# Four-block modulated network: spatial gating, RWKV recurrence, latent attention, spatial gating

A Trainium2 kernel in Tile, and a series of changes to it. Each change is traced through the code, then its result is given.

The kernel keeps the activations `xT` in SBUF, feature-major, and passes them through four blocks: `sgu`, `rwkv`, `mla` and a second `sgu` whose outputs are stored. The weights that pass through `wparts` arrive by DMA into `raw` tiles and are split into `hi` and `lo` parts, so that TensorE products of rounded parts add up in PSUM to nearly fp32 accuracy; ScalarE and VectorE evacuate, gate and normalise. The modulation vectors `mods` come from the condition: those of the first block through matmuls in `ada_first`, spread over `sgu` by generators, the others through VectorE reductions in `ada_rest`. Each phase opens its pools in which tiles of one tag share a fixed number of slots, so, when all of them are held, a tile's first write waits until an earlier tile of that tag is released. Semaphores are generated from tile accesses, and slots of one tag are handed out in the order in which the code first writes the tiles.

## The inputs

The reference program's inputs, by name, type and shape:

~~~text
x: float32 [1, 256, 1024]
c: float32 [1, 1024]
ctx: float32 [1, 256, 1024]
c_ctx: float32 [1024]
ada_w: float32 [4, 1024, 3072]
ada_b: float32 [4, 3072]
sgu_w_in: float32 [2, 1024, 6144]
sgu_gain: float32 [2, 2048]
sgu_w_s: float32 [2, 8, 128, 128]
sgu_b_s: float32 [2, 8, 128]
sgu_w_out: float32 [2, 2048, 1024]
rwkv_mu: float32 [1, 6, 1024]
rwkv_w_in: float32 [1, 4, 1024, 1024]
rwkv_w_lora1: float32 [1, 2, 1024, 64]
rwkv_w_lora2: float32 [1, 2, 64, 1024]
rwkv_w0: float32 [1, 2, 1024]
rwkv_a_lora1: float32 [1, 2, 1024, 64]
rwkv_a_lora2: float32 [1, 2, 64, 1024]
rwkv_a0: float32 [1, 2, 1024]
rwkv_k_k: float32 [1, 1024]
rwkv_k_a: float32 [1, 1024]
rwkv_r_k: float32 [1, 16, 64]
rwkv_ln_gain: float32 [1, 1024]
rwkv_ln_bias: float32 [1, 1024]
rwkv_w_out: float32 [1, 1024, 1024]
mla_w_in: float32 [1, 1024, 3136]
mla_q_norm: float32 [1, 768]
mla_kv_norm: float32 [1, 256]
mla_w_uq: float32 [1, 768, 3072]
mla_w_ukv: float32 [1, 256, 4096]
mla_qk_gain_q: float32 [1, 192]
mla_qk_gain_k: float32 [1, 192]
mla_w_out: float32 [1, 2048, 1024]
~~~

## The kernel

This version passes the check below. Parts that the changes do not touch are left out, as marked.

~~~python
from contextlib import ExitStack
from itertools import chain as chained, islice
import numpy as np
import concourse.bass as bass
import concourse.tile as tile
from concourse import mybir
F32 = mybir.dt.float32
F32R = mybir.dt.float32r
AF = mybir.ActivationFunctionType
ALU = mybir.AluOpType
AX = mybir.AxisListType
PSUM = bass.MemoryType.PSUM
D = 1024
KD = 8
T = 512
RMS_EPS = 1e-6
def fm_tiles(w, kb, ob):
    n = w.shape[1] // (ob * 128)
    return np.ascontiguousarray(w.reshape(kb, 128, n, ob * 128).transpose(2, 1, 0, 3).reshape(n, 128, kb * ob * 128))
def tm_tiles(w, kc, nc=512):
    k, n = w.shape
    t = w.reshape(k // (128 * kc), kc, 128, n // nc, nc).transpose(3, 0, 2, 1, 4)
    return np.ascontiguousarray(t.reshape(-1, 128, kc * nc))
def cols(v):
    return v.reshape(-1, 128).T
def layout(inp):
# ... lines 27 to 48 left out
    for nm in "wa":
        o[f"rw_{nm}1"] = fm_tiles(a[f"rwkv_{nm}_lora1"][0].transpose(1, 0, 2).reshape(D, 128), 8, 1)
        o[f"rw_{nm}2"] = np.tile(a[f"rwkv_{nm}_lora2"][0].transpose(1, 0, 2), (2, 1, 1))
# ... lines 52 to 56 left out
    o["masks"] = np.tile(np.concatenate([strict, incl], 1), (2, 1))
    o["bd"] = np.kron(np.eye(2, dtype=f), np.ones((64, 64), f))
    w = a["mla_w_in"][0]
    o["ml_cq"] = fm_tiles(w[:, 0:768], 8, 1)
# ... lines 61 to 72 left out
    o["ml_vec"] = np.concatenate([cols(a["mla_q_norm"][0]), cols(a["mla_kv_norm"][0])]
                                 + [np.stack([g[0:128], np.tile(g[128:192], 2)], 1) for g in (gq, gk)], 1)
# ... lines 75 to 77 left out
    o["rope"] = np.stack([np.tile(fn(ang).astype(f).T, (4, 1)) for fn in (np.cos, np.sin)], 1)
# ... lines 79 to 85 left out
def body(tc, I, out):
    nc = tc.nc
    ctx = ExitStack()
    const = ctx.enter_context(tc.tile_pool(name="const", bufs=1))
    V, S, PE = nc.vector, nc.scalar, nc.tensor
    def ps(name, tag=None):
        tag = tag or env["ps"][0][0]
        return env["pp"].tile([128, 512], F32, tag=tag, name=name, bufs=dict(env["ps"])[tag])
    def pool(stack, name, **kw):
        return stack.enter_context(tc.tile_pool(name=name, bufs=1, reuse_waits="tile", **kw))
    def act_set(name):
        tc.keep_in_program_order(S.preload_act_table_set(name))
    def interleave(*flows):
        flows = [[0, *(f if isinstance(f, tuple) and len(f) else (f, 1000))] for f in flows]
        flows = [[d, iter(f), n] for d, f, n in flows]
        while flows:
            f = min(flows, key=lambda x: x[0] / x[2])
            f[0] += 1
            if next(f[1], flows) is flows:
                flows.remove(f)
    env = {}
    def at(name, dtype=F32, shape=(128, 512)):
        if shape[1] <= 256 and env["nb"]:
            return env["a"].tile(list(shape), dtype, tag="b", name=name, bufs=env["nb"])
        return env["a"].tile(list(shape), dtype, tag="a", name=name, bufs=env["na"])
    def small(name, shape, dtype=F32):
        return const.tile(list(shape), dtype, name=name)
    class phase:
        def __init__(self, name, na, npair, raw=3, nb=0, psum=(("ps", 8),), wn=2048, hi=2, apart=False):
            self.name, self.apart = name, apart
            self.set = {"na": na, "npair": npair, "raw": raw, "nb": nb, "ps": psum, "wn": wn, "hi": hi}
        def __enter__(self):
            self.stack = ExitStack()
            env.update(self.set)
            env["w"] = env["wh"] = pool(self.stack, "w" + self.name)
            env["s"] = None
            if self.apart:
                env["s"] = pool(self.stack, "s" + self.name, side="right")
                env["wh"] = pool(self.stack, "h" + self.name, side="right")
            env["a"] = pool(self.stack, "a" + self.name)
            env["pp"] = pool(self.stack, "p" + self.name, space=PSUM)
        def __exit__(self, *e):
            self.stack.close()
    def load(name, src, shape):
        t = const.tile(list(shape), F32, name=name)
        nc.sync.dma_start(out=t, in_=src)
        return t
    cond = load("cond", I["cond"], [128, KD, 2])
    xT = const.tile([128, KD, T], F32, name="xT")
# ... lines 135 to 139 left out
    ones = const.tile([128, 128], F32, name="ones")
    nc.gpsimd.memset(ones, 1.0)
    eps = const.tile([128, 1], F32, name="eps")
    nc.gpsimd.memset(eps, RMS_EPS)
    def wload(src, n=None):
        return next(wparts(src, n))
    def wparts(src, n=None, parts=1):
        wp, size = env["w"], env["wn"]
        n = n or size
        raw = wp.tile([128, size], F32, tag="raw", name="raw", bufs=env["raw"])
        nc.sync.dma_start(out=raw[:, :n], in_=src)
        hi = env["wh"].tile([128, size], F32R, tag="hi", name="hi", bufs=env["hi"])
        lo = env["wh"].tile([128, size], F32R, tag="lo", name="lo", bufs=env["hi"])
        for i in range(0, n, n // parts):
            sl = slice(i, i + n // parts)
            S.copy(hi[:, sl], raw[:, sl])
            (nc.gpsimd if parts > 1 and i else V).tensor_tensor(lo[:, sl], raw[:, sl], hi[:, sl], ALU.subtract)
            if parts > 1:
                yield hi, lo
        yield hi, lo
    def silu_cond():
        scp = env["a"].tile([128, KD, 32], F32, tag="scp", name="scp")
        nc.gpsimd.memset(scp, 0.0)
        th = small("th", [128, KD, 2])
        S.activation(th, cond, AF.Tanh, scale=0.5)
        V.scalar_tensor_tensor(out=th, in0=th, scalar=1.0, in1=cond, op0=ALU.add, op1=ALU.mult)
        V.tensor_scalar(scp[:, :, 0:2], th, 0.5, None, ALU.mult)
        return scp
    mods = [const.tile([128, 24, 2], F32, name=f"mod{i}") for i in range(4)]
    def ada_load(chunks):
        raws = {}
        for n in chunks:
            for q in range(4):
                raws[n, q] = env["a"].tile([128, 2, T], F32, tag="p", name="adaw", bufs=env["npair"])
                nc.sync.dma_start(out=raws[n, q].rearrange("p k c -> p (k c)"), in_=I["ada_w0"][n, :, q * 1024:q * 1024 + 1024])
        return raws
    def ada_first(chunks, raws):
        pt = ps("adaT")
        for n in chunks:
            pm = ps("adap")
            for h in range(2):
                for kk in range(4):
                    k = h * 4 + kk
                    PE.matmul(pm[32 * kk:32 * kk + 32, :], scp[:, k, :], raws[n, k // 2][:, k % 2, :],
                              start=(h == 0), stop=(h == 1), tile_position=(0, 32 * kk))
            m4 = at("m4")
            S.copy(m4, pm)
            yield
            for q in range(4):
                f = n * 4 + q
                PE.matmul(pt[:, 2 * f:2 * f + 2], m4[:, q * 128:(q + 1) * 128], sel2, start=True, stop=True)
            f = slice(n * 4, n * 4 + 4)
            for c in range(2):
                V.tensor_tensor(mods[0][:, f, c], pt[:, 0:48].rearrange("p (f c) -> p f c", c=2)[:, f, c], ada_b[:, 0, f], ALU.add)
            if n in (2, 3):
                V.tensor_scalar(mods[0][:, f, :], mods[0][:, f, :], 1.0, None, ALU.add)
    def ada_rest():
        with ExitStack() as stack:
            p = pool(stack, "ada")
            scb = p.tile([128, 2, D], F32, name="scb")
            t = p.tile([128, 2, D], F32, tag="raw", name="t", bufs=2)
            nc.sync.dma_start(out=scb, in_=I["condr"].to_broadcast([128, 2, D]))
            S.activation(t, scb, AF.Tanh, scale=0.5)
            V.scalar_tensor_tensor(out=t, in0=t, scalar=1.0, in1=scb, op0=ALU.add, op1=ALU.mult)
            V.tensor_scalar(scb, t, 0.5, None, ALU.mult)
            junk = p.tile([128, D], F32, name="junk")
            for i in range(1, 4):
                m = mods[i]
                for t in range(12):
                    raw = p.tile([128, 2, D], F32, tag="raw", name="adaw", bufs=2)
                    nc.sync.dma_start(out=raw, in_=I["ada_wT"][i - 1, t].rearrange("p (f k) -> p f k", f=2))
                    for f in range(2):
                        for c in range(2):
                            if c or (i < 3 and (i < 2 or t < 8)):
                                V.scalar_tensor_tensor(out=junk, in0=raw[:, f, :], scalar=1.0, in1=scb[:, c, :], op0=ALU.mult,
                                                       op1=ALU.mult, accum_out=m[:, t * 2 + f, c:c + 1])
                    yield
                for c in range(2):
                    n = 24 if c or i < 2 else 16 if i < 3 else 0
                    if n:
                        V.tensor_tensor(m[:, 0:n, c], m[:, 0:n, c], ada_b[:, i, 0:n], ALU.add)
                        V.tensor_scalar(m[:, 8:16, c], m[:, 8:16, c], 1.0, None, ALU.add)
    accp = pool(ctx, "acc")
    state = {"acc": accp.tile([128, T], F32, name="acc"), "sq": lambda: at("h")}
    def sq_add(k, t0, t1=T, q=slice(0, 4)):
        cut = lambda t: t[:, t0:t1] if q == slice(0, 4) else t[:, t0:t1].rearrange("p (q t) -> p q t", q=4)[:, q]
        acc, x = cut(state["acc"]), cut(xT[:, k, :])
        if k == 0:
            S.activation(acc, x, AF.Square)
        else:
            sq = cut(state["sq"]())
            S.activation(sq, x, AF.Square)
            V.tensor_tensor(acc, acc, sq, ALU.add)
    def segs(t0):
        return [(c, max(t0, 256 * c), 256 * c + 256) for c in range(2) if 256 * c + 256 > t0]
    def rsqrt_bc(dst, src, scale, bias):
        S.activation(dst, src, AF.Ln, scale=scale, bias=bias)
        return S.activation(dst, dst, AF.Exp, scale=-0.5)
    def norm_rstd(t0, r=None):
        p = ps("ssq")
        PE.matmul(p[:, t0:T], ones, state["acc"][:, t0:T], start=True, stop=True)
        r = at("rstd") if r is None else r
        rsqrt_bc(r[:, t0:T], p[:, t0:T], 1.0 / D, eps)
        return r
    def seg_rstd(c):
        p, cs = ps("ssq"), slice(c * 256, c * 256 + 256)
        PE.matmul(p[:, cs], ones, state["acc"][:, cs], start=True, stop=True)
        rsqrt_bc(state["acc"][:, cs], p[:, cs], 1.0 / D, eps)
    def norm_mod(m, t0, hs, r, ks):
        for k in ks:
            h = at("h")
            V.tensor_tensor(h[:, t0:T], xT[:, k, t0:T], r[:, t0:T], ALU.mult)
            for c, a, b in segs(t0):
                if c:
                    V.tensor_scalar(h[:, a:b], h[:, a:b], m[:, 8 + k, c:c + 1], m[:, k, c:c + 1], ALU.mult, ALU.add)
                else:
                    S.activation(h[:, a:b], h[:, a:b], AF.Identity, scale=m[:, 8 + k, c:c + 1], bias=m[:, k, c:c + 1])
            split(h[:, t0:T], hs[k][:, :, t0:T])
    def pair(name, n=T):
        return env["a"].tile([128, 2, n], F32R, tag="p" if n == T else "a", name=name, bufs=env["npair"] if n == T else env["na"])
    def split(src, x):
        S.copy(x[:, 0], src)
        V.tensor_tensor(x[:, 1], src, x[:, 0], ALU.subtract)
    def mm3(p, whi, wlo, x, start, stop):
        if x.shape[2] == 256:
            PE.matmul(p, whi, x, start=start, stop=False)
            PE.matmul(p[:, 0:256], wlo, x[:, 0], start=False, stop=stop)
        else:
            PE.matmul(p, whi, x[:, 0], start=start, stop=False)
            PE.matmul(p, whi, x[:, 1], start=False, stop=False)
            PE.matmul(p, wlo, x[:, 0], start=False, stop=stop)
    def both(p, n, name="pb"):
        t = at(name, shape=(128, n))
        S.copy(t, p[:, 0:n])
        if n == 256:
            V.tensor_tensor(t, t, p[:, 256:512], ALU.add)
        return t
    def out_proj(src, sT, m, t0, sq=True, done=None, ob=2, seam=None):
        for o in range(4 if seam else KD):
            p = ps("op")
            if o % ob == 0:
                hi, lo = wload(src[o // ob])
            for k in range(8):
                sl = slice((k * ob + o % ob) * 128, (k * ob + o % ob + 1) * 128)
                mm3(p, hi[:, sl], lo[:, sl], sT[k], k == 0, k == 7)
            if t0:
                for c in range(2):
                    V.scalar_tensor_tensor(out=xT[:, o, t0:T], in0=p[:, c * 256:c * 256 + 256], scalar=m[:, 16 + o, 1:2],
                                           in1=xT[:, o, t0:T], op0=ALU.mult, op1=ALU.add)
            else:
                for c, a, b in segs(t0):
                    V.scalar_tensor_tensor(out=xT[:, o, a:b], in0=p[:, a:b], scalar=m[:, 16 + o, c:c + 1],
                                           in1=xT[:, o, a:b], op0=ALU.mult, op1=ALU.add)
            if sq:
                sq_add(o, t0)
            if done:
                done(o)
            yield
        if seam:
            ws = [wload(src[o]) for o in (2, 3)]
            for c in range(2):
                cs = slice(c * 256, c * 256 + 256)
                for o in range(4, KD):
                    p = ps("op")
                    hi, lo = ws[o // 2 - 2]
                    for k in range(8):
                        sl = slice((k * ob + o % ob) * 128, (k * ob + o % ob + 1) * 128)
                        PE.matmul(p[:, 0:256], hi[:, sl], sT[k][:, 0, cs], start=k == 0, stop=False)
                        PE.matmul(p[:, 0:256], hi[:, sl], sT[k][:, 1, cs], start=False, stop=False)
                        PE.matmul(p[:, 0:256], lo[:, sl], sT[k][:, 0, cs], start=False, stop=k == 7)
                    V.scalar_tensor_tensor(out=xT[:, o, cs], in0=p[:, 0:256], scalar=m[:, 16 + o, c:c + 1], in1=xT[:, o, cs],
                                           op0=ALU.mult, op1=ALU.add)
                    sq_add(o, cs.start, cs.stop)
                    if (c, o) == (1, 4):
                        seam(0)
                    yield
    def sgu(j, m, t0, done=None, first=None, early=None, later=(), head=None):
        later = iter(later)
        n = T - t0
        tbs = list(range(t0 // 128, 4))
        r = norm_rstd(t0)
        head = head or wload(I[f"sgu_v{j}"][0])
        if first:
            first()
        hs = [pair("hp") for _ in range(KD)]
        norm_mod(m, t0, hs, r, range(4 if early else 8))
        ss = const.tile([128, 4, 4], F32, tag="ss", name="ss")
        v = {}
        for c in range(4):
            if c == 1:
                next(later, None)
            pv = {tb: ps("pv") for tb in tbs}
            for half in range(2):
                if c == 2:
                    next(later, None)
                if early and (c, half) == (0, 1):
                    early()
                    norm_mod(m, t0, hs, r, range(4, 8))
                whi, wlo = wload(I[f"sgu_v{j}"][c * 2 + half]) if c + half else head
                for kk in range(4):
                    k = half * 4 + kk
                    for tb in tbs:
                        sl = slice(tb * 128, tb * 128 + 128)
                        ws_ = slice(kk * 512, kk * 512 + 512)
                        PE.matmul(pv[tb], hs[k][:, 0, sl], whi[:, ws_], start=k == 0, stop=False)
                        PE.matmul(pv[tb], hs[k][:, 0, sl], wlo[:, ws_], start=False, stop=False)
                        PE.matmul(pv[tb], hs[k][:, 1, sl], whi[:, ws_], start=False, stop=k == 7)
            for tb in tbs:
                if tb % 2 == 0:
                    v2 = env["a"].tile([128, 2, T], F32, tag="p", name="v", bufs=env["npair"])
                v[c, tb] = v2[:, tb % 2, :]
                S.activation(v[c, tb], pv[tb], AF.Gelu_apprx_tanh)
                sq = at("vsq")
                S.activation(sq, v[c, tb], AF.Square, accum_out=ss[:, tb, c:c + 1])
        gain = load(f"sgu_gain{j}", I[f"sgu_gain{j}"], [128, 16])
        ws = env["a"].tile([128, 8, 128], F32, tag="ws", name="ws")
        nc.sync.dma_start(out=ws, in_=I[f"sgu_ws{j}"])
        bs = env["a"].tile([128, 8, 128], F32, tag="bs", name="bs")
        nc.sync.dma_start(out=bs, in_=I[f"sgu_bs{j}"])
        gh = const.tile([128, 16], F32, name=f"gh{j}")
        V.tensor_scalar(gh, gain, 0.5, None, ALU.mult)
        bh = bs
        V.tensor_scalar(bh, bs, 0.5, None, ALU.mult)
        rs = const.tile([128, 4], F32, tag="rs", name="rs")
        V.tensor_reduce(out=rs[:, t0 // 128:], in_=ss[:, t0 // 128:, :], op=ALU.add, axis=AX.X)
        rsqrt_bc(rs[:, t0 // 128:], rs[:, t0 // 128:], 1.0 / 2048, eps)
        for c in range(4):
            for tb in tbs:
                V.tensor_scalar(v[c, tb], v[c, tb], rs[:, tb:tb + 1], None, ALU.mult)
        sT = []
        nb = n // 128
        for g in range(8):
            pu, pz = [], []
            for nm, dst in (("u", pu), ("z", pz)):
                whi, wlo = wload(I[f"sgu_{nm}{j}"][g])
                for b in range(2):
                    p = ps("p" + nm)
                    for k in range(KD):
                        sl = slice(k * 256 + b * 128, k * 256 + b * 128 + 128)
                        mm3(p, whi[:, sl], wlo[:, sl], hs[k][:, :, t0:T], k == 0, k == 7)
                    dst.append(both(p, 256, nm) if n == 256 else p)
                if g == 4 and nm == "u":
                    interleave(op)
            for b in range(2):
                pm = ps("pm")
                for i, tb in enumerate(tbs):
                    d0 = g * 256 + b * 128
                    PE.matmul(pm[:, i * 128:(i + 1) * 128], v[d0 // 512, tb][:, d0 % 512:d0 % 512 + 128], ws[:, g, :],
                              start=True, stop=True)
                q = g * 2 + b
                tz, gu, mx = at("tz", shape=(128, n)), at("gu", shape=(128, n)), at("mx", shape=(128, n))
                S.activation(tz, pz[b], AF.Tanh, scale=0.5)
                V.scalar_tensor_tensor(out=tz, in0=tz, scalar=1.0, in1=pz[b], op0=ALU.add, op1=ALU.mult)
                S.activation(gu, pu[b], AF.Gelu_apprx_tanh)
                V.tensor_tensor(gu, gu, tz, ALU.mult)
                V.scalar_tensor_tensor(out=mx.rearrange("p (c q) -> p c q", c=nb),
                                       in0=pm[:, 0:n].rearrange("p (c q) -> p c q", c=nb), scalar=gh[:, q:q + 1],
                                       in1=bh[:, g, None, :].to_broadcast([128, nb, 128]), op0=ALU.mult, op1=ALU.add)
                V.tensor_tensor(mx, mx, gu, ALU.mult)
                s = env["s"].tile([128, 2, n], F32R, tag="s", name="s", bufs=8) if env["s"] else pair("s", n)
                split(mx, s)
                sT.append(s)
            if g % 4 == 3:
                last = g == 7
                if last and j == 0:
                    act_set("natural_log_exp_and_others")
                op = out_proj(I[f"sgu_o{j}"][4 * (g // 4):4 * (g // 4) + 4], sT, m, t0, sq=last and j == 0, done=done if last else None, seam=seg_rstd if last and j == 0 else None)
                sT = []
                if last:
                    interleave(op)
    KAPPA2 = 0.5 * float(np.exp(-0.5))
    H = [slice(0, 64), slice(64, 128)]
    def rwkv(m):
# ... lines 413 to 415 left out
        bdm = const.tile([128, 128], F32, name="bdm")
        V.tensor_scalar(bdm, bd, 1.0 / 64, None, ALU.mult)
        half = const.tile([128, 5, 8], F32, name="half")
        V.tensor_scalar(half[:, 0:4, :], vec[:, 6:10, :], 0.5, None, ALU.mult)
        V.tensor_scalar(half[:, 4, :], vec[:, 11, :], 0.5, None, ALU.mult)
        hvec = const.tile([128, 3, 8], F32, name="hvec")
        V.tensor_scalar(hvec, vec[:, 12:15, :], 0.5, None, ALU.mult)
        kab = const.tile([128, 8], F32, name="kab")
        V.tensor_scalar(kab, half[:, 4, :], -1.0, 1.0, ALU.mult, ALU.add)
        eps12 = const.tile([128, 1], F32, name="eps12")
        nc.gpsimd.memset(eps12, 1e-12)
        epsln = const.tile([128, 1], F32, name="epsln")
        nc.gpsimd.memset(epsln, 64e-5)
        lstack = ExitStack()
        dp = lstack.enter_context(tc.tile_pool(name="dram", bufs=1, space=bass.MemoryType.DRAM))
        spill = {}
        vt = [dp.tile([T, D], F32, name=f"vt{n}") for n in range(2)]
        xz = dp.tile([128, KD, T], F32, name="xz")
        vstack, hstack = ExitStack(), ExitStack()
        xp = pool(vstack, "xv", side="right")
        xv = xp.tile([128, KD, T], F32, name="xv")
        wl = xp.tile([128, T], F32, name="wl")
        al = xp.tile([128, T], F32, name="al")
        omk = const.tile([128, 8], F32, name="omk")
        V.tensor_scalar(omk, vec[:, 1, :], -1.0, 1.0, ALU.mult, ALU.add)
        hmk = const.tile([128, 8], F32, name="hmk")
        V.tensor_scalar(hmk, vec[:, 1, :], 0.5, None, ALU.mult)
        with phase("1", 5, 12, 2):
            hx = pool(hstack, "hx")
            hp, xx = [], []
            parts = [wparts(I["rw_k"][i], None, 8) for i in range(2)]
            head = {}
            rstd, ks = state["acc"], []
            def keyed(c):
                cs = slice(c * 256, c * 256 + 256)
                for k in range(KD):
                    if c == 0:
                        head.update(enumerate([next(p) for p in parts]))
                        hp.append(hx.tile([128, 2, 258], F32, tag="hp", name="hp", bufs=8))
                        nc.gpsimd.memset(hp[k][:, :, 0:258:257], 0.0)
                        xx.append(hx.tile([128, 2, 256], F32, tag="xx", name="xx", bufs=8))
                        ks.append(pair("xs"))
                    p, h, x = hp[k], hp[k][:, c, 1:257], xx[k][:, c]
                    V.tensor_tensor(h, xT[:, k, cs], rstd[:, cs], ALU.mult)
                    S.activation(h, h, AF.Identity, scale=m[:, 8 + k, c:c + 1], bias=m[:, k, c:c + 1])
                    nc.gpsimd.tensor_tensor(x, p[:, c, 0:256], p[:, c, 2:258], ALU.add)
                    t = at("xs")[:, 0:256]
                    S.activation(t, h, AF.Identity, scale=omk[:, k:k + 1])
                    V.scalar_tensor_tensor(out=t, in0=x, scalar=hmk[:, k:k + 1], in1=t, op0=ALU.mult, op1=ALU.add)
                    split(t, ks[k][:, :, cs])
            def centered():
                for k in range(KD):
                    V.scalar_tensor_tensor(out=xx[k], in0=xx[k], scalar=0.5, in1=hp[k][:, :, 1:257], op0=ALU.mult, op1=ALU.subtract)
            def lerp1(c, k, t):
                V.scalar_tensor_tensor(out=t.rearrange("p (c t) -> p c t", c=2), in0=xx[k], scalar=vec[:, c, k:k + 1],
                                       in1=hp[k][:, :, 1:257], op0=ALU.mult, op1=ALU.add)
                return t
            def lerp(c):
                res = []
                for k in range(KD):
                    x = pair("xs")
                    split(lerp1(c, k, at("xs")), x)
                    res.append(x)
                return res
            late = []
            def proj(src, ob, n, xs, evac, lag=0, first=1, head={}, seam=None):
                o = 0
                while o < n:
                    os = range(o, o + (first if o == 0 else 1))
                    w, pp = {}, {}
                    for o in os:
                        if o % ob == 0:
                            w[o // ob] = hi, lo = head.get(o // ob) or wload(src[o // ob], 1024 * ob)
                        w[o // ob] = hi, lo
                        pp[o] = ps("pj")
                    for c in range(2 if seam and o < first else 0):
                        cs = slice(c * 256, c * 256 + 256)
                        for k in range(KD):
                            if (c, k) == (0, 2):
                                seam()
                            for o in os:
                                sl = slice((k * ob + o % ob) * 128, (k * ob + o % ob + 1) * 128)
                                hi, lo = w[o // ob]
                                PE.matmul(pp[o][:, cs], hi[:, sl], xs[k][:, 0, cs], start=k == 0, stop=False)
                                PE.matmul(pp[o][:, cs], hi[:, sl], xs[k][:, 1, cs], start=False, stop=False)
                                PE.matmul(pp[o][:, cs], lo[:, sl], xs[k][:, 0, cs], start=False, stop=k == KD - 1)
                    for k in range(0 if seam and o < first else KD):
# ... lines 503 to 514 left out
            def low(nm, c, fn, dst):
                hi, lo = wload(I[f"rw_{nm}1"][0], 1024)
                p = ps("plo")
                for k in range(KD):
                    x = pair("xs")
                    split(lerp1(c, k, at("xs")), x)
                    mm3(p, hi[:, k * 128:k * 128 + 128], lo[:, k * 128:k * 128 + 128], x, k == 0, k == KD - 1)
                    yield
                S.activation(dst, p, fn)
                yield
            def mixes():
                for k in range(KD):
                    lerp1(2, k, xv[:, k, :])
                    yield
                for k in range(KD):
                    nc.sync.dma_start(out=xz[:, k, :], in_=lerp1(3, k, at("xs")))
                    yield
            def keep(nm):
                def f(o, p):
                    t = hx.tile([128, T], F32, tag="ev", name="ev", bufs=3)
                    S.copy(t, p)
                    spill[nm, o] = dp.tile([128, T], F32, name=f"{nm}{o}")
                    nc.scalar.dma_start(out=spill[nm, o], in_=t)
                    if nm == "k":
                        kk, sq = hx.tile([128, T], F32, tag="kk", name="kk", bufs=6), hx.tile([128, T], F32, tag="kk", name="kksq", bufs=6)
                        V.tensor_scalar(kk, p, vec[:, 10, o:o + 1], None, ALU.mult)
                        S.activation(sq, kk, AF.Square)
                        def normalize():
                            q = ps("kks")
                            PE.matmul(q, bd, sq, start=True, stop=True)
                            rsqrt_bc(sq, q, 1.0, eps12)
                            V.tensor_tensor(kk, kk, sq, ALU.mult)
                            spill["kk", o] = dp.tile([128, T], F32, name=f"kk{o}")
                            nc.sync.dma_start(out=spill["kk", o], in_=kk)
                        late.append(normalize)
                return f
            def second():
                seg_rstd(1)
                keyed(1)
                centered()
# ... lines 555 to 563 left out
        def st(tag, shape, bufs, dtype=F32):
            return sp.tile(list(shape), dtype, tag=tag, name=tag, bufs=bufs)
        def ct(tag, shape, bufs, dtype=F32):
            return cp.tile(list(shape), dtype, tag=tag, name=tag, bufs=bufs)
# ... lines 568 to 584 left out
        def rev(t, n):
            v = t.rearrange("p (s t) -> p s t", s=2)
            return v[:, :, ::-1] if n else v
        def seg(t):
            return t.rearrange("p (s t) -> p s t", s=2)
        two = lambda t: t.rearrange("p r t -> p (r t)")
        NF = 7
        def features(g, f):
            f["12"] = st("12", [128, 4, 8], 3)
            for pr in range(2):
# ... lines 595 to 604 left out
                def second(p, nm, n):
                    PE.matmul(p, w2[nm][0][:, n], lora[nm][:, n], start=True, stop=False)
                    PE.matmul(p, w2[nm][1][H[n]], lora[nm][H[n], n], start=False, stop=True)
                def fetch(nm, tag="f", n=NF):
                    t = st(tag, [128, T], n)
                    nc.sync.dma_start(out=t, in_=spill[nm, o])
                    return t
                ko, ro, kk = fetch("k"), fetch("r"), fetch("kk")
                kd = []
                for n in range(2):
# ... lines 615 to 628 left out
                    P = Pt[n]
# ... lines 630 to 632 left out
                    yield
                    def r4(x):
                        return rev(x, n).rearrange("p s (c t) -> p s c t", c=4)
                    for sg in range(2):
# ... lines 637 to 657 left out
                if pr == 0:
                    spill["rk", g] = dp.tile([128, 2, T], F32, name=f"rk{g}")
                nc.sync.dma_start(out=spill["rk", g][:, pr], in_=kd[0])
                yield
        def inverse(f):
            X = f["X"] = st("X", [128, 32, 64], 2)
# ... lines 664 to 699 left out
            GT = st("Tm", [128, 32, 32], 1)
# ... lines 701 to 723 left out
        def stacked(bk, h, i):
            j = 2 * (i % 4) + h
            return bk[H[h], j:j + 2, :].rearrange("p a s -> p (a s)")
# ... lines 727 to 764 left out
        def chain(g, f):
            X = f["X"]
            s0 = None
            nxt = f["first"]
            LH = [(l, h) for l in range(4) for h in range(2)]
            for i in range(8):
# ... lines 771 to 787 left out
                Z = ct("Z", [128, 4, 64], 1)
# ... lines 789 to 855 left out
        def bonus(g, c, b):
            ts = slice(c * 256, c * 256 + 256)
            v = ct("fin", [128, 2, 256], 3)
            nc.sync.dma_start(out=b, in_=spill["rk", g][:, :, ts])
            nc.sync.dma_start(out=v, in_=spill["v", g][:, :, ts])
            pb = ps("bon", "f" if g == 3 else "c")
            PE.matmul(pb, bd, two(b), start=True, stop=True)
            V.tensor_tensor(two(b), pb, two(v), ALU.mult)
            for pr in range(2):
                o = g * 2 + pr
                S.activation(b[:, pr], b[:, pr], AF.Identity, bias=hvec[:, 2, o:o + 1])
            yield
        ALL = slice(0, 4)
        def quarters(q):
            if q == ALL:
                return lambda t: t, lambda p: p.rearrange("p (r t) -> p r t", r=2)
            return (lambda t: t.rearrange("p r (q t) -> p r q t", q=4)[:, :, q],
                    lambda p: p[:, 0:256].rearrange("p (r q t) -> p r q t", r=2, q=2))
# ... lines 874 to 896 left out
        def wout(g, oo, w):
            nc.sync.dma_start(out=w.rearrange("p k o c -> p (k o c)"), in_=I["rw_o"][oo, :, g * 512:g * 512 + 512])
            return w
# ... lines 900 to 917 left out
        flip = vw.tile([128, 128], F32, tag="flip", name="flip", bufs=1)
        V.tensor_copy(flip, ident[:, ::-1])
        def wv(i):
            w = vw.tile([128, 4, T], F32, tag="w", name="wv", bufs=3)
            nc.sync.dma_start(out=w.rearrange("p k c -> p (k c)"), in_=I["rw_v"][i])
            return w
        wvs = [wv(i) for i in range(2)]
        def values():
            for c in range(2):
                ws = [wvs.pop(0) if wvs else wv(c * 2 + hf) for hf in range(2)]
                vs = []
                for tb in range(4):
# ... lines 930 to 932 left out
                    v = vw.tile([128, T], F32, tag="v", name="v", bufs=8)
# ... lines 934 to 938 left out
                    vr = vw.tile([128, T], F32, tag="vr", name="vr", bufs=2)
# ... lines 940 to 947 left out
                for oo in range(4):
# ... lines 949 to 952 left out
                    t = vw.tile([128, T], F32, tag="v", name="v", bufs=8)
                    S.copy(t, p)
                    if o % 2 == 0:
                        spill["v", o // 2] = dp.tile([128, 2, T], F32, name=f"v{o // 2}")
# ... lines 957 to 992 left out
    def mla(m):
        with phase("2", 0, 0, 4, psum=(("pA", 4), ("pB", 4)), wn=1024, hi=3):
            ep = env["a"]
            def tl(tag, shape, bufs, dtype=F32):
                return ep.tile(list(shape), dtype, tag=tag, name=tag, bufs=bufs)
# ... lines 998 to 1008 left out
            X = slice(256, 512)
# ... lines 1010 to 1025 left out
            def mm256(w, xs, dst):
                p = ps("fm", "pA")
                for k, x in enumerate(xs):
                    sl = slice(k * 128, k * 128 + 128)
                    mm3(p, w[0][:, sl], w[1][:, sl], x, k == 0, k == len(xs) - 1)
                S.copy(dst, p[:, 0:256])
                V.tensor_tensor(dst, dst, p[:, 256:512], ALU.add)
# ... lines 1033 to 1083 left out
            def rotate(dst, src):
                p = ps("sw", "pA")
                PE.matmul(p[:, 0:256], swap, src, start=True, stop=True)
                t = tl("t1", q256, 4)
                V.tensor_tensor(t, p[:, 0:256], rope[:, 1], ALU.mult)
                V.tensor_tensor(dst, src, rope[:, 0], ALU.mult)
                V.tensor_tensor(dst, dst, t, ALU.add)
# ... lines 1091 to 1095 left out
                def keys(hh):
                    p = ps("kn", "pA")
                    for k in range(2):
                        sl = slice(k * 256 + hh * 128, k * 256 + hh * 128 + 128)
                        mm3(p, w[0][:, sl], w[1][:, sl], ckv[k], k == 0, k == 1)
                    t = kt()
                    S.copy(t, p)
                    sq = tl("lt", [128, T], 4)
                    S.activation(sq, t, AF.Square)
                    V.tensor_tensor(sq[0:64], sq[0:64], krs, ALU.add)
                    d["kn"].append(t)
                    return sq
                def scaled(hh, sq):
                    p = ps("kss", "pA")
                    PE.matmul(p, ones, sq, start=True, stop=True)
                    hf = slice(64 * hh, 64 * hh + 64)
                    r = tl("lt", [128, T], 4)
                    rsqrt_bc(r, p, 1.0 / 192, eps)
                    t = d["kn"][hh]
                    V.scalar_tensor_tensor(out=t, in0=t, scalar=vec[:, 10:11], in1=r, op0=ALU.mult, op1=ALU.mult)
                    V.tensor_tensor(d["krh"][hf], krg[hf], r[hf], ALU.mult)
                def values(tb):
                    p = ps("pv", "pA")
                    t = tl("v", [128, 2, 256], 4)
                    for b in range(2):
                        pp_ = p[:, b * 256:b * 256 + 256]
                        for k in range(2):
                            sl, ws = slice((tb + b) * 128, (tb + b) * 128 + 128), slice(512 + k * 256, 768 + k * 256)
                            PE.matmul(pp_, ckv[k][:, 0, sl], w[0][:, ws], start=k == 0, stop=False)
                            PE.matmul(pp_, ckv[k][:, 0, sl], w[1][:, ws], start=False, stop=False)
                            PE.matmul(pp_, ckv[k][:, 1, sl], w[0][:, ws], start=False, stop=k == 1)
                        d["v"].append(t[:, b])
                    S.copy(t.rearrange("p a b -> p (a b)"), p)
# ... lines 1129 to 1147 left out
                def queries(hh):
                    hf = slice(64 * hh, 64 * hh + 64)
                    t = tl("qn", q256, 4)
                    mm256(wload(I["ml_qn"][g * 2 + hh], 768), cq, t)
                    sq = tl("t1", q256, 4)
                    S.activation(sq, t, AF.Square)
                    V.tensor_tensor(sq[hf], sq[hf], qrs[hf], ALU.add)
                    S.activation(t, t, AF.Identity, scale=vec[:, 8:9])
                    d["qn"].append(t)
                    return sq
                def norms(hh, sq):
                    pq = ps("qss", "pA")
                    for qb in range(2):
                        PE.matmul(pq[:, qb:qb + 1], sq[:, qb * 128:qb * 128 + 128], ones[:, 0:1], start=True, stop=True)
                    rh = rq[:, hh * 2:hh * 2 + 2]
                    S.activation(rh, pq[:, 0:2], AF.Ln, scale=1.0 / 192, bias=eps)
                    S.activation(rh, rh, AF.Exp, scale=-0.5, bias=lsc)
# ... lines 1165 to 1192 left out
            def attend(g, d, before):
                rq = d["rq"]
                for hh in range(2):
                    hf = slice(64 * hh, 64 * hh + 64)
                    pt = []
                    for qb in range(2):
                        qs = slice(qb * 128, qb * 128 + 128)
                        j = hh * 2 + qb
                        p = ps("sc", "pB")
                        PE.matmul(p, d["qn"][hh][:, qs], d["kn"][hh], start=True, stop=False)
                        PE.matmul(p[:, 0:256], d["qo"][hf, qs], d["krh"][hf, 0:256], start=False, stop=False)
                        PE.matmul(p[:, 256:512], d["qr"][hf, qs], d["krh"][hf, 256:512], start=False, stop=True)
                        sm = tl("sm", [128, 4], 4)
                        V.tensor_reduce(out=sm[:, 0:1], in_=p, op=ALU.max, axis=AX.X)
# ... lines 1207 to 1213 left out
                        if qb == 0:
                            prev = before.pop()
                            for _ in range(2):
                                next(prev, None)
                                yield
                    yield from prev
                    before.append(weighted(d, hh, g * 2 + hh, pt))
            cq = [tl("cq", [128, 2, 256], 6, F32R) for _ in range(6)]
# ... lines 1222 to 1224 left out
            def latents():
                yield from latent(ckvr, 6, 256, T, ckv)
                S.activation(krs, kr[0:64], AF.Square)
                S.activation(krg, kr, AF.Identity, scale=vec[:, 11:12])
                krr = tl("t1", q256, 4)
                rotate(krr, krg[:, X])
                V.tensor_copy(krg[:, X], krr)
                yield
                yield from latent(cqr, 0, 768, 256, cq)
            nxt = {}
            before = [iter(())]
            interleave((gates(), 16), (chained(latents(), project(0, nxt)), 22))
            for g in range(8):
                cur, nxt = nxt, {}
                if g == 5:
                    first = out_proj(I["ml_o"][0:8], sT[0:8], m, 256, sq=False, ob=1)
                flows = [(attend(g, cur, before), 10), (project(g + 1, nxt), 12) if g < 7 else ()]
                flows.reverse()
                if g >= 5:
                    flows.append((islice(first, 3), 3))
                interleave(*flows)
            interleave(before.pop())
            interleave(out_proj(I["ml_o"][8:16], sT[8:16], m, 256, ob=1))
    def store(o):
        nc.sync.dma_start(out=out[:, o, :], in_=xT[:, o, T - out.shape[2]:T])
    with phase("0", 4, 16, 3, apart=True):
        scp = silu_cond()
        for k in range(KD):
            sq_add(k, 0)
        act_set("natural_log_exp_and_others")
        raws = ada_load((0,))
        head0 = wload(I["sgu_v0"][0])
        raws.update(ada_load((2,)))
        def first():
            interleave(ada_first((0, 2), raws))
            raws.update(ada_load((1, 3)))
        def later():
            r4 = ada_load((4,))
            yield
            interleave(ada_first((4,), r4))
            r5 = ada_load((5,))
            yield
            interleave(ada_first((5,), r5))
            yield
        sgu(0, mods[0], 0, first=first, early=lambda: interleave(ada_first((1, 3), raws)), later=later(), head=head0)
        for _ in ada_rest():
            pass
    rwkv(mods[1])
    mla(mods[2])
    with phase("3", 20, 12, 3, hi=3):
        sgu(1, mods[3], 256, done=store)
    ctx.close()
def kernel(**inputs):
    import concourse.bacc as _bacc
    from concourse.bass_utils import run_bass_kernel_spmd as _run
    nc = _bacc.Bacc("TRN2", target_bir_lowering=False, num_devices=1, dynamic_dma_scratch_size=1024)
    arrays, aps = {}, {}
    for name, a in layout(inputs).items():
        arrays[f"in_{name}"] = a
        aps[name] = nc.dram_tensor(f"in_{name}", a.shape, mybir.dt.from_np(a.dtype), kind="ExternalInput").ap()
    o = nc.dram_tensor("out_0", (128, KD, 256), F32, kind="ExternalOutput").ap()
    with tile.TileContext(nc) as tc:
        body(tc, aps, o)
    r = _run(nc, [arrays], core_ids=[0])
# ... lines 1289 to 1291 left out
~~~

## The check

Each version is built for the chip and then run in the instruction-level simulator with its race detector on. The run must end, and the outputs must be finite and agree with the reference within bounds. A version can fail by a data race (a PSUM bank conflict among them), a semaphore race, a deadlock, NaN or inf, wrong values, a read of memory that it has not written, or a refusal by the build. The simulator fills memory that was never written with NaN and refuses most reads of bytes that still belong to an earlier tile. Tile gives a tile its slot at its first write; tiles of one tag take their slots in the order in which the code first writes them, while other ready work may be reordered; a deadlock over slots is found when the kernel is built.

## Change 1, to the kernel above

~~~diff
--- before.py
+++ after.py
@@ -326,12 +326,10 @@
         ss = const.tile([128, 4, 4], F32, tag="ss", name="ss")
         v = {}
         for c in range(4):
-            if c == 1:
+            if c == 3:
                 next(later, None)
             pv = {tb: ps("pv") for tb in tbs}
             for half in range(2):
-                if c == 2:
-                    next(later, None)
                 if early and (c, half) == (0, 1):
                     early()
                     norm_mod(m, t0, hs, r, range(4, 8))
@@ -360,6 +358,7 @@
         V.tensor_scalar(gh, gain, 0.5, None, ALU.mult)
         bh = bs
         V.tensor_scalar(bh, bs, 0.5, None, ALU.mult)
+        next(later, None)
         rs = const.tile([128, 4], F32, tag="rs", name="rs")
         V.tensor_reduce(out=rs[:, t0 // 128:], in_=ss[:, t0 // 128:, :], op=ALU.add, axis=AX.X)
         rsqrt_bc(rs[:, t0 // 128:], rs[:, t0 // 128:], 1.0 / 2048, eps)
@@ -378,6 +377,7 @@
                         sl = slice(k * 256 + b * 128, k * 256 + b * 128 + 128)
                         mm3(p, whi[:, sl], wlo[:, sl], hs[k][:, :, t0:T], k == 0, k == 7)
                     dst.append(both(p, 256, nm) if n == 256 else p)
+                    next(later, None)
                 if g == 4 and nm == "u":
                     interleave(op)
             for b in range(2):
@@ -1261,11 +1261,11 @@
         def later():
             r4 = ada_load((4,))
             yield
-            interleave(ada_first((4,), r4))
+            yield from ada_first((4,), r4)
             r5 = ada_load((5,))
             yield
-            interleave(ada_first((5,), r5))
-            yield
+            yield
+            yield from ada_first((5,), r5)
         sgu(0, mods[0], 0, first=first, early=lambda: interleave(ada_first((1, 3), raws)), later=later(), head=head0)
         for _ in ada_rest():
             pass
~~~

This change moves the steps of `later` to further points in `sgu`, with chunk 5 of the modulation weights loaded and consumed inside the `g` loop. Two things are to be checked: whether `r5` can get its `p` slots without waiting on work ordered behind its own `adap` tile in tag `ps`, and whether `mods[0]` is complete for chunks 4 and 5 before `out_proj` reads it.

In tag `p`, 8 `hs` and 6 `v` tiles hold 14 of 16 slots when `c == 3` requests `r4`. Two of its tiles enter; `ada_first((4,), r4)` reads and frees them, the other two follow, then the last two `v`. Now `hs` and `v` hold all 16.

`next(later, None)` stands inside `for b in range(2)`, so `r5` is requested at `g == 0`, `u`, `b == 0`, and its `adap` is written at `z`, `b == 0`. `hs` is read until `g == 7`. The first `v` tiles to go, `v[0, tb]`, are read by the `pm` matmuls of `g == 0` and `g == 1`. In tag `ps` the code writes `adap` before the second `pz` and every `pm`. So `r5` waits for `v[0, tb]`, that waits for `pm` of `g == 1`, `pm` waits its turn behind `adap`, and `adap` waits for `r5`. The circle is closed.

The sixth call, at `z`, `b == 1`, would complete chunk 5 ahead of `interleave(op)` at `g == 4`; the circle stops the kernel before it.

Verdict: it deadlocks.

Result: the version deadlocked.

~~~text
DeadlockException: Deadlock detected!
Tile adaw_887 (needed by I-888, InstDMACopy from kernel.py::174) is waiting for a slot of tag 'p' of pool 'a0' (bufs=16); all of that tag's slots are held by hp_210, hp_211, hp_212, hp_213, hp_214, hp_215, hp_216, hp_217, v_409, v_416, v_535, v_542, v_661, v_668, v_795, v_802.
Tile hi_1086 (needed by I-1088, InstTensorCopy from kernel.py::155) is waiting for a slot of tag 'hi' (without tag= or offset=, a tile's tag is its name) of pool 'h0' (bufs=2); all of that tag's slots are held by hi_1030, hi_922.
Tile raw_1320 (needed by I-1321, InstDMACopy from kernel.py::150) is waiting for a slot of tag 'raw' (without tag= or offset=, a tile's tag is its name) of pool 'w0' (bufs=3); all of that tag's slots are held by raw_1084, raw_1174, raw_1230.
[cut]
~~~

## Change 2, to the kernel above

~~~diff
--- before.py
+++ after.py
@@ -326,7 +326,7 @@
         ss = const.tile([128, 4, 4], F32, tag="ss", name="ss")
         v = {}
         for c in range(4):
-            if c == 1:
+            if c == 3:
                 next(later, None)
             pv = {tb: ps("pv") for tb in tbs}
             for half in range(2):
@@ -360,6 +360,7 @@
         V.tensor_scalar(gh, gain, 0.5, None, ALU.mult)
         bh = bs
         V.tensor_scalar(bh, bs, 0.5, None, ALU.mult)
+        next(later, None)
         rs = const.tile([128, 4], F32, tag="rs", name="rs")
         V.tensor_reduce(out=rs[:, t0 // 128:], in_=ss[:, t0 // 128:, :], op=ALU.add, axis=AX.X)
         rsqrt_bc(rs[:, t0 // 128:], rs[:, t0 // 128:], 1.0 / 2048, eps)
@@ -378,6 +379,7 @@
                         sl = slice(k * 256 + b * 128, k * 256 + b * 128 + 128)
                         mm3(p, whi[:, sl], wlo[:, sl], hs[k][:, :, t0:T], k == 0, k == 7)
                     dst.append(both(p, 256, nm) if n == 256 else p)
+                    next(later, None)
                 if g == 4 and nm == "u":
                     interleave(op)
             for b in range(2):
@@ -1261,11 +1263,11 @@
         def later():
             r4 = ada_load((4,))
             yield
-            interleave(ada_first((4,), r4))
+            yield from ada_first((4,), r4)
             r5 = ada_load((5,))
             yield
-            interleave(ada_first((5,), r5))
-            yield
+            yield
+            yield from ada_first((5,), r5)
         sgu(0, mods[0], 0, first=first, early=lambda: interleave(ada_first((1, 3), raws)), later=later(), head=head0)
         for _ in ada_rest():
             pass
~~~

This change starts `later` at the two halves of `c == 2`, resumes it at `c == 3`, and runs its remaining steps after `bh` and inside the `g` loop. Two things are to be checked: whether six `next(later, None)` calls reach the end of chunk 5 before `out_proj` reads `mods[0]`, and whether `r5`, requested before the last `v` tiles, can cycle through the free `p` slots.

`later` suspends after loading `r4`, inside `ada_first((4,), r4)`, at two plain `yield` lines after `r5`, and inside `ada_first((5,), r5)`: five stops, so the sixth call ends it. The calls fall at both halves of `c == 2`, at `c == 3`, after `bh`, and at `g == 0`, `u`, `b == 0` and `b == 1`. `out_proj` first runs at `g == 4`, so both chunks are written ahead of it.

In tag `p`, 8 `hs`, 4 `v` and `r4` fill 16 slots; the matmuls into `adap` in the second half free `r4`, and two more `v` make 14. `r5` gets two slots, and its other two tiles and the last two `v` queue behind.

The second `adap` needs a `ps` slot. Four `pv` of `c == 3` are held, unable to reach `v`, and one `pu` comes before it: five of 8. So `adap` starts, its matmuls with `h == 0` free two tiles, the other two load and are consumed, and the last `v` tiles enter. No wait returns to `adap`.

Verdict: it passes the check.

Result: the version passed the check.

## Change 3, on top of change 2

~~~diff
--- before.py
+++ after.py
@@ -326,12 +326,10 @@
         ss = const.tile([128, 4, 4], F32, tag="ss", name="ss")
         v = {}
         for c in range(4):
-            if c == 3:
+            if c == 1:
                 next(later, None)
             pv = {tb: ps("pv") for tb in tbs}
             for half in range(2):
-                if c == 2:
-                    next(later, None)
                 if early and (c, half) == (0, 1):
                     early()
                     norm_mod(m, t0, hs, r, range(4, 8))
~~~

This change requests chunk 4 at `c == 1`, drops the two steps at `c == 2`, and so shifts the later steps of `later` toward the `g` loop. Two things are to be checked: whether `r4` can be released in time for the last `v` tiles, and whether the `p` slots `r5` needs are freed by work that does not follow its `adap` tile in tag `ps`.

In tag `p`, 8 `hs` tiles, two `v` of `c == 0`, four `r4` tiles and two `v` of `c == 1` fill all 16 slots. The readers of `r4` are the `adap` matmuls, issued by the call after `bh`. The first `v` of `c == 2` therefore waits for `r4`, since `hs` and the earlier `v` tiles are read in the `g` loop. Until that `v` is written, none of the four `pv` of `c == 2` is released. The four `pv` of `c == 3` take the other half of the 8 `ps` slots, and they too wait for `v` tiles. `adap` comes next in `ps` and finds no slot. So `v` waits for `r4`, `r4` for `adap`, `adap` for `pv`, and `pv` for `v`.

`r5` holds a second fault. It is requested at `g == 0`, `u`, `b == 0`, when 8 `hs` and 8 `v` would fill `p`. `v[0, tb]` goes only after the `pm` of `g == 1`, which follow the `adap` of chunk 5 in `ps`. `r5` comes after chunk 4's `adap` work, so the first circle is met first.

Verdict: it deadlocks.

Result: the version deadlocked.

~~~text
DeadlockException: Deadlock detected!
Tile v_669 (needed by I-670, InstActivation from kernel.py::349) is waiting for a slot of tag 'p' of pool 'a0' (bufs=16); all of that tag's slots are held by adaw_423, adaw_425, adaw_427, adaw_429, hp_210, hp_211, hp_212, hp_213, hp_214, hp_215, hp_216, hp_217, v_409, v_416, v_543, v_550.
Tile adap_819 (needed by I-820, InstMatmult from kernel.py::183) is waiting for a slot of tag 'ps' of pool 'p0' (bufs=8); all of that tag's slots are held by pv_557, pv_558, pv_559, pv_560, pv_683, pv_684, pv_685, pv_686.
Tile hi_1030 (needed by I-1032, InstTensorCopy from kernel.py::155) is waiting for a slot of tag 'hi' (without tag= or offset=, a tile's tag is its name) of pool 'h0' (bufs=2); all of that tag's slots are held by hi_852, hi_922.
[cut]
~~~

## Change 4, on top of change 2

~~~diff
--- before.py
+++ after.py
@@ -120,8 +120,10 @@
             env["w"] = env["wh"] = pool(self.stack, "w" + self.name)
             env["s"] = None
             if self.apart:
-                env["s"] = pool(self.stack, "s" + self.name, side="right")
-                env["wh"] = pool(self.stack, "h" + self.name, side="right")
+                self.last = ExitStack()
+                env["close"] = self.last.close
+                env["s"] = pool(self.last, "s" + self.name, side="right")
+                env["wh"] = pool(self.last, "h" + self.name, side="right")
             env["a"] = pool(self.stack, "a" + self.name)
             env["pp"] = pool(self.stack, "p" + self.name, space=PSUM)
         def __exit__(self, *e):
@@ -330,8 +332,6 @@
                 next(later, None)
             pv = {tb: ps("pv") for tb in tbs}
             for half in range(2):
-                if c == 2:
-                    next(later, None)
                 if early and (c, half) == (0, 1):
                     early()
                     norm_mod(m, t0, hs, r, range(4, 8))
@@ -398,7 +398,7 @@
                                        in0=pm[:, 0:n].rearrange("p (c q) -> p c q", c=nb), scalar=gh[:, q:q + 1],
                                        in1=bh[:, g, None, :].to_broadcast([128, nb, 128]), op0=ALU.mult, op1=ALU.add)
                 V.tensor_tensor(mx, mx, gu, ALU.mult)
-                s = env["s"].tile([128, 2, n], F32R, tag="s", name="s", bufs=8) if env["s"] else pair("s", n)
+                s = pair("s", n)
                 split(mx, s)
                 sT.append(s)
             if g % 4 == 3:
@@ -443,7 +443,7 @@
         hmk = const.tile([128, 8], F32, name="hmk")
         V.tensor_scalar(hmk, vec[:, 1, :], 0.5, None, ALU.mult)
         with phase("1", 5, 12, 2):
-            hx = pool(hstack, "hx")
+            hx = pool(hstack, "hx", side="right")
             hp, xx = [], []
             parts = [wparts(I["rw_k"][i], None, 8) for i in range(2)]
             head = {}
@@ -1249,7 +1249,7 @@
             interleave(out_proj(I["ml_o"][8:16], sT[8:16], m, 256, ob=1))
     def store(o):
         nc.sync.dma_start(out=out[:, o, :], in_=xT[:, o, T - out.shape[2]:T])
-    with phase("0", 4, 16, 3, apart=True):
+    with phase("0", 4, 20, 3):
         scp = silu_cond()
         for k in range(KD):
             sq_add(k, 0)
~~~

This change runs phase "0" without `apart` and with 20 `p` slots, takes `s` from `pair`, moves `hx` to the right side, and drops the `later` steps at `c == 2`. Two things are to be checked: whether anything still needs the pools on `self.last` or a call of `env["close"]`, and whether `hs`, `v`, `r5` and `s` can share the `p` slots without a deadlock.

`self.last` and `env["close"]` are set under `if self.apart:`, and `phase("0", 4, 20, 3)` leaves `apart` at False. There `env["s"]` is None and `env["wh"]` is the same pool as `env["w"]`, where `hi` and `lo` keep their own tags. The three pools are on `self.stack`, which `__exit__` closes. `env["close"]` is a new key that the diff never calls, so nothing is left open. `hx` opens on the right after `xp`, as a separate pool.

In tag `p`, 8 `hs` and 6 `v` tiles, then `r4` at `c == 3`, then two `v` fill exactly 20 slots. Each `pv` can therefore be released, `adap` after `bh` consumes `r4`, and `r5` takes its four slots. The call at `g == 0`, `z`, `b == 0` consumes `r5` ahead of the first `split(mx, s)`.

The eight `s` tiles of `g` 0 to 3 take those four slots, two of `v[0, tb]` and two of `v[1, tb]`. The last are freed by the `pm` matmuls of `g == 3`, which read no `s`. `out_proj` at `g == 4` frees the eight for the second half.

Verdict: it passes the check.

Result: the version passed the check.
